# A change to a kernel

A Trainium2 kernel in Tile. Each change is traced through the code before it is run; then its result is given, and at the end why.

## The inputs

From the reference program:

~~~python
D_MODEL = 1024
BATCH = 1
SEQ = 128
DEPTH = 2
DEC_BATCH = 1
DEC_SEQ = 1024
PAST_LEN = 128
GRID_W = 64
N_MIXERS = 2
N_LRU_LAYERS = (DEPTH + 1) // 2
N_SG_LAYERS = DEPTH // 2
LRU_WIDTH = (4 * D_MODEL // 3) // 128 * 128
LRU_HEADS = LRU_WIDTH // 128
LRU_BLOCK = LRU_WIDTH // LRU_HEADS
LRU_C = 8.0
CONV_W = 4
CHUNK = 128
SG_WIDTH = 2 * D_MODEL
SG_GROUPS = 8
SG_GROUP_DIM = SG_WIDTH // SG_GROUPS
N_EXPERTS = 16
EC_FACTOR = 2
EXPERT_FF = D_MODEL
RMS_EPS = 1e-6
POS_BASE = 10000.0
kernel_name = 'hybrid_rglru_sgmlp_ec_diffusion_step'
~~~

The reference program's inputs, by name, type and shape:

~~~text
x_prompt: float32 [1, 128, 1024]
x_sample: float32 [1, 1024, 1024]
state_lru: float32 [1, 1, 2, 1280]
c: float32 [1, 1024]
c_ctx: float32 [1024]
norm1_g: float32 [2, 1024]
norm2_g: float32 [2, 1024]
w_mod: float32 [2, 1024, 6144]
b_mod: float32 [2, 6144]
lru_w_in: float32 [1, 1024, 2560]
lru_conv_w: float32 [1, 4, 1280]
lru_conv_b: float32 [1, 1280]
lru_w_a: float32 [1, 2, 10, 128, 128]
lru_b_a: float32 [1, 2, 1280]
lru_w_x: float32 [1, 2, 10, 128, 128]
lru_b_x: float32 [1, 2, 1280]
lru_lam: float32 [1, 2, 1280]
lru_w_out: float32 [1, 1280, 1024]
sg_w_in: float32 [1, 1024, 4096]
sg_norm_g: float32 [1, 2048]
sg_w_s: float32 [1, 8, 128, 128]
sg_b_s: float32 [1, 8, 128]
sg_w_out: float32 [1, 2048, 1024]
moe_router: float32 [2, 1024, 16]
moe_w_gate: float32 [2, 16, 1024, 1024]
moe_w_up: float32 [2, 16, 1024, 1024]
moe_w_down: float32 [2, 16, 1024, 1024]
final_norm_g: float32 [1024]
~~~

## The kernel

This version passes the check below. Parts that the changes do not touch are left out, as marked.

~~~python
import math
from contextlib import ExitStack
from itertools import islice
import concourse.bass as bass
import concourse.tile as tile
from concourse import mybir
from concourse._compat import with_exitstack
F32 = mybir.dt.float32
F32R = mybir.dt.float32r
BF = mybir.dt.bfloat16
F16 = mybir.dt.float16
I32 = mybir.dt.int32
# ... lines 13 to 15 left out
PSUM = bass.MemoryType.PSUM
DRAM = bass.MemoryType.DRAM
D = 1024
NS = 1024
NP = 128
P = 128
KD = D // P
# ... lines 23 to 27 left out
NE = 16
FF = 1024
CAPS = 128
CAPP = 16
NCH = 9
W = 1158
WP = W // 3
PCOL = 1027
EPS = 1e-6
UP, DOWN = 2.0 ** 12, 2.0 ** -4
@with_exitstack
def tile_trunk(
    ctx: ExitStack,
    tc: tile.TileContext,
    x_prompt, x_sample, state_lru, c, c_ctx, norm1_g, norm2_g, w_mod, b_mod,
    lru_w_in, lru_conv_w, lru_conv_b, lru_w_a, lru_b_a, lru_w_x, lru_b_x, lru_lam, lru_w_out,
    sg_w_in, sg_norm_g, sg_w_s, sg_b_s, sg_w_out,
    moe_router, moe_w_gate, moe_w_up, moe_w_down, final_norm_g,
    k_ident, k_before, k_slot, k_row, k_pick, k_col, k_sel, k_tok, k_bits,
    y_prompt, y_sample, new_state,
):
    nc = tc.nc
    V, A, PE, G, SP = nc.vector, nc.scalar, nc.tensor, nc.gpsimd, nc.sync
    def pool_of(es, name, bufs=1, space=None, side=None):
        kw = {} if space is None else {"space": space}
        if side is not None:
            kw["side"] = side
        return es.enter_context(tc.tile_pool(name=name, bufs=bufs, reuse_waits="tile", **kw))
    cp = ctx.enter_context(tc.tile_pool(name="cp", bufs=1))
    sm = ctx.enter_context(tc.tile_pool(name="sm", bufs=2))
    dp = ctx.enter_context(tc.tile_pool(name="dp", bufs=1, space=DRAM))
    ctx.enter_context(tc.manual_schedule())
    x_d = dp.tile([NS, D], F32, name="x_d")
    xn_d = dp.tile([NS, D], F32, name="xn_d")
    mod_d = dp.tile([DEPTH, 2, D], F32, name="mod_d")
    hg_d = dp.tile([NH - 1, P, NS + NP], F32, name="hg_d")
    v_d = dp.tile([4, NCH, P, 512], F32, name="v_d")
    NK = SGW // P
    mt_d = dp.tile([NCH, 4, P, 4 * P], F32, name="mt_d")
    cond = cp.tile([P, KD, 2], F32, name="cond")
    A.dma_start(cond[:, :, 0], c_ctx.rearrange("(p k) -> p k", k=KD))
    A.dma_start(cond[:, :, 1], c.rearrange("o (p k) -> (o p) k", k=KD))
    ident = cp.tile([P, P], F32, name="ident")
    A.dma_start(ident, k_ident)
    sc = cp.tile([P, KD, 32], F32, name="sc")
    V.memset(sc, 0.0)
    A.activation(sc[:, :, 0:2], cond, AF.Silu)
    before = cp.tile([P, P], BF, name="before")
    slot1 = cp.tile([P, P], BF, name="slot1")
    ones = cp.tile([P, P], BF, name="ones")
    tie = cp.tile([P, P], BF, name="tie")
    zero = cp.tile([P, 1], F32, name="zero")
    V.memset(zero, 0.0)
    half = cp.tile([P, 1], F32, name="half")
    V.memset(half, -0.5)
    V.memset(ones, 1.0)
    sel = cp.tile([P, NE], F32, name="sel")
    bits = cp.tile([P, 15, 3], I32, name="bits")
    tok_c = cp.tile([P, 8, 2], BF, name="tok_c")
    NG, ST = 110, 142
    par = cp.tile([P, 162], F32, name="par")
    def rstd_var(ss, n, width, name):
        v = sm.tile([P, NCH], F32, tag="rs_v", name="rsv" + name)[:, :width]
        V.tensor_scalar(v, ss, 1.0 / n, EPS, op0=OP.mult, op1=OP.add)
        r = sm.tile([P, NCH], F32, tag="rs_r", name="rsr" + name)[:, :width]
        G.tensor_tensor(r, v, half.to_broadcast([P, width]), op=OP.pow)
        return v, r
    def rstd_end(out, v, r, width, name):
        t = sm.tile([P, NCH], F32, tag="rs_t", name="rst" + name)[:, :width]
        V.tensor_mul(t, r, r)
        V.scalar_tensor_tensor(t, t, -0.5, v, op0=OP.mult, op1=OP.mult)
        V.scalar_tensor_tensor(out, t, 1.5, r, op0=OP.add, op1=OP.mult)
    def split(raw, hi, lo):
        A.copy(hi, raw)
        V.tensor_sub(lo, raw, hi)
    wt = cp.tile([P, 1], F32, name="warm")
    def warm(func):
        A.activation(wt, ident[:, 0:1], func)
    NORM = {}
    modc = {}
    state = {}
    class Mod:
        def __init__(self, l, c0, alloc, psum):
            self.l, self.c0, self.alloc, self.psum = l, c0, alloc, psum
# ... lines 112 to 130 stand in the diff
                          start=(k == 0), stop=(k == KD - 1))
        def end(self):
            self.ev = self.b
            V.tensor_add(self.ev, self.ps, self.b)
            for t in range(4):
                c = self.c0 + 512 * t
                if c // D == 2:
                    SP.dma_start(mod_d[self.l, :, c - 2 * D:c - 2 * D + 512], self.ev[32 * t:32 * t + 2, :])
        def cols(self):
            a0 = self.c0 // D
            pt = self.psum(f"modT{self.id}").rearrange("p (q r) -> p q r", q=4)
            for q in range(4):
                PE.transpose(pt[:, q], self.ev[:, P * q:P * (q + 1)], ident)
            for a in (a0, a0 + 1):
                if a == 2:
                    continue
                t = modc[self.l, a] = cp.tile([P, 2, KD], F32, name=f"modc{self.l}_{a}")
                for h in range(2):
                    r = 32 * (2 * (a - a0) + h)
                    V.tensor_copy(t[:, :, 4 * h:4 * h + 4], pt[:, :, r:r + 2].rearrange("p q m -> p m q"))
    def norm_cols(l, i):
        a = 0 if i == 1 else 3
        s = cp.tile([P, 2, KD], F32, name=f"ns_{l}_{i}")
        for m in range(2):
            V.scalar_tensor_tensor(s[:, m], modc[l, a + 1][:, m], 1.0, par[:, NG + 16 * (i - 1) + 8 * l:][:, :KD],
                                   op0=OP.add, op1=OP.mult)
        NORM[l, i] = s, modc[l, a]
    def gate_row(l, m, pool, n=None):
        cs = slice(0, D) if n is None else slice(512 * n, 512 * (n + 1))
        t = pool.tile([P, cs.stop - cs.start], F32, tag="g1", name=f"g1_{l}_{m}_{n}", bufs=1 if n is None else 2)
        SP.dma_start(t, mod_d[l, m:m + 1, cs].broadcast_to([P, cs.stop - cs.start]))
        return t
    class Pos:
        def __init__(self, pool):
            self.pick = pool.tile([16, NS], F32R, name="pick")
            G.dma_start(self.pick, k_pick)
            row = pool.tile([16, 512], F32, name="row")
            SP.dma_start(row, k_row)
            self.hi = pool.tile([16, 512], F32R, name="row_hi")
            self.lo = pool.tile([16, 512], F32R, name="row_lo")
            split(row, self.hi, self.lo)
            self.col = pool.tile([P, 512], F32, name="col")
            SP.dma_start(self.col, k_col)
        def mul(self, ch, ps):
            PE.matmul(ps, self.pick[:, rows(ch)], self.hi, start=True, stop=False)
            PE.matmul(ps, self.pick[:, rows(ch)], self.lo, start=False, stop=True)
        def add(self, xt, ps):
            V.tensor_add(xt[:, 0:512], xt[:, 0:512], ps)
            V.tensor_add(xt[:, 512:], xt[:, 512:], self.col)
    def rows(ch):
        return slice(ch * P, (ch + 1) * P)
    def conds(ch):
        return 1 if ch < 8 else 0
    def load_router(l, pool):
        rt = pool.tile([P, KD, 32], F32, name=f"rt{l}", bufs=1)
        G.memset(rt, 0.0)
        G.dma_start(rt[:, :, 0:NE], moe_router[l].rearrange("(k p) e -> p k e", p=P))
        return rt
    class Post:
        def __init__(self, l, pool, pspool, carry, alloc, apart=False):
            self.l, self.pool, self.ps, self.alloc, self.apart = l, pool, pspool, alloc, apart
            if apart:
                self.g1 = gate_row(l, 1, pool, 0)
                self.ss0 = sm.tile([P, NCH], F32, tag="ssx", name=f"ss0{l}", bufs=1)
            else:
                self.g1 = gate_row(l, 1, pool)
            self.rt = load_router(l, pool)
            self.lg = carry.tile([P, NCH, NE], F32, name=f"lg{l}")
            self.xnp = carry.tile([P, D], F32, tag="xnp", name=f"xnp{l}")
            self.xt, self.xn, self.hT, self.half = {}, {}, {}, {}
        def fetch(self, ch):
            if ch < 8:
                xt = self.xt[ch] = self.alloc("xt", f"pxt{self.l}_{ch}")
                SP.dma_start(xt, x_d[rows(ch), :])
        def fetch_half(self, ch):
            if ch < 8:
                xt = self.xt[ch] = self.pool.tile([P, 512], F32, tag="xh", name=f"pxh{self.l}_{ch}", bufs=2)
                SP.dma_start(xt, x_d[rows(ch), 0:512])
        def first_half(self, ch, yps):
            xt = self.xt.pop(ch)
# ... lines 211 to 213 left out
            if ch < 8:
                G.dma_start(x_d[rows(ch), 0:512], xt)
        def residual(self, ch, n, yps):
            l, xt = self.l, self.xt[ch]
            if ch not in self.half:
                self.half[ch] = (self.alloc("yt", f"pyt{l}_{ch}"),
                                 sm.tile([P, 2], F32, tag="ss2", name=f"pss{l}_{ch}"))
# ... lines 221 to 229 left out
            G.dma_start(x_d[rows(ch), new], xt[:, new])
            s1 = sm.tile([P, 1], F32, tag="ss", name=f"psum{l}_{ch}")
            V.tensor_add(s1, self.ss0[:, ch:ch + 1] if self.apart else ss[:, 0:1], ss[:, 1:2])
            r = sm.tile([P, 1], F32, tag="rstd", name=f"prstd{l}_{ch}")
# ... lines 234 to 236 left out
            G.dma_start(xn_d[rows(ch), :], t)
        def last(self, yps):
            l, xt, t = self.l, state["x8"], self.xnp
            g1 = self.g1 if self.apart else gate_row(l, 0, self.pool)
            ss = sm.tile([P, 2], F32, tag="ss2", name=f"pss{l}_8")
            s1, r, v, rr = (sm.tile([P, 1], F32, tag="last", name=f"last{l}_{i}", bufs=4) for i in range(4))
            cs = slice(0, 512), slice(512, 1024)
            def take():
                for n in sorted(yps):
                    A.copy(t[:, cs[n]], yps[n])
# ... lines 247 to 262 left out
        def turn(self, ch):
            l, m, xn = self.l, conds(ch), self.xn.pop(ch)
            s, sh = NORM[l, 2]
            hT = self.hT[ch] = self.alloc("hT", f"hT{l}_{ch}").rearrange("p (k t) -> p k t", k=KD)
            for h in range(2):
                ps = self.ps.tile([P, 4, P], F32, tag="tr", name=f"ptr{l}_{ch}_{h}")
                for k in range(4):
                    PE.transpose(ps[:, k], xn[:, P * (4 * h + k):P * (4 * h + k + 1)], ident)
                for k in range(4):
                    j = 4 * h + k
                    if h == 1 and (ch == 7 or self.apart and ch < 8):
                        V.tensor_scalar(hT[:, j], ps[:, k], s[:, m, j:j + 1], sh[:, m, j:j + 1],
                                        op0=OP.mult, op1=OP.add)
                    else:
                        A.activation(hT[:, j], ps[:, k], AF.Identity, bias=sh[:, m, j:j + 1], scale=s[:, m, j:j + 1])
# ... lines 278 to 280 left out
        def logits_mul(self, ch):
            l, hT = self.l, self.hT.pop(ch)
            self.pl = self.ps.tile([P, P], F32, tag="misc", name=f"pl{l}_{ch}", bufs=1)
            for h in range(2):
                for q in range(4):
                    PE.matmul(self.pl[32 * q:32 * q + 32, :], self.rt[:, 4 * h + q, :], hT[:, 4 * h + q, :],
# ... lines 287 to 298 left out
    def softmax(l, lg, af, ex):
        mx = sm.tile([P, 8], F32, tag="mx", name=f"mx{l}")
        V.tensor_reduce(mx, lg, axis=AX.X, op=OP.max)
        V.tensor_tensor(ex, lg, mx[:, :, None].to_broadcast([P, 8, NE]), op=OP.subtract)
        A.activation(ex, ex, AF.Exp)
        V.tensor_reduce(mx, ex, axis=AX.X, op=OP.add)
        V.reciprocal(mx, mx)
        V.tensor_tensor(af, ex, mx[:, :, None].to_broadcast([P, 8, NE]), op=OP.mult)
    class Route:
        def __init__(self, l, post, keep, pool, pspool, wide):
# ... lines 309 to 314 left out
            self.pt = keep.tile([P, KD, NE * CAPP], F32, name=f"pt{l}")
# ... lines 316 to 326 left out
        def room(self, name, shape, dt, bufs=1):
# ... lines 328 to 345 left out
        def finish(self):
# ... lines 347 to 350 left out
            pp = self.ps.tile([P, 2, 8, NE], F32, tag="tr", name=f"pre{l}")
# ... lines 352 to 394 left out
        def slots(self, e, ps):
            s = sm.tile([P, 5], F32, tag="sls", name=f"sls{self.l}_{e}")
# ... lines 397 to 399 left out
        def weigh(self):
            l, lg = self.l, self.post.lg[:, 8]
            self.mx = sm.tile([P, 2], F32, tag="mxp", name=f"mxp{l}")
            self.pe = sm.tile([P, NE], F32, tag="exp", name=f"exp{l}")
# ... lines 404 to 406 left out
        def share(self):
            V.reciprocal(self.mx[:, 1:2], self.mx[:, 1:2])
            V.tensor_scalar_mul(self.af[:, 8], self.pe, self.mx[:, 1:2])
            self.big = sm.tile([P, 2, NE], F32, tag="big", name=f"big{self.l}", bufs=1)
# ... lines 411 to 414 left out
        def spread(self, q):
# ... lines 416 to 419 left out
            for i in range(4):
                A.activation(d[:, i], ps[:, P * i:P * (i + 1)], AF.Identity, bias=self.big[:, 1, 4 * q + i:4 * q + i + 1])
        def halve(self):
            xnp = self.post.xnp.rearrange("t (k p) -> t k p", p=P)
            self.xh, self.xl = (self.room(n, [P, KD, P], F32R) for n in ("xph", "xpl"))
            A.copy(self.xh, xnp)
# ... lines 426 to 431 left out
        def slots_prompt(self):
# ... lines 433 to 435 left out
            rk = sm.tile([P, NE], F32, tag="rk", name=f"rk{self.l}")
# ... lines 437 to 446 left out
        def prompt_keep(self, j):
            sh2, s2 = NORM[self.l, 2][1], NORM[self.l, 2][0]
            ps = self.ptp.pop(j)
            for i in range(2):
                k = 2 * j + i
                if j % 2:
                    V.tensor_scalar(self.pt[:, k], ps[:, i], s2[:, 0, k:k + 1], sh2[:, 0, k:k + 1], op0=OP.mult, op1=OP.add)
                else:
                    A.activation(self.pt[:, k], ps[:, i], AF.Identity, bias=sh2[:, 0, k:k + 1], scale=s2[:, 0, k:k + 1])
        def weights(self):
            self.og = self.room("og", [P, NE, CAPP], F32)
            V.tensor_tensor(self.og, self.oh.bitcast(F32), self.af[:, 8, :, None].to_broadcast([P, NE, CAPP]), op=OP.mult)
            self.ogT = self.ps.tile([P, 4, P], F32, tag="tr", name=f"ogT{self.l}")
# ... lines 460 to 473 left out
                f()
            post.logits(7)
            y8[10]()
            post.gather(7)
            self.start()
            for f in y8[11:15]:
                f()
            D, R = self.within, self.after = [[] for _ in range(15)], [[] for _ in range(15)]
            for i, f in enumerate(y8[15:]):
                R[i // 2].append(f)
            s = (len(y8) - 16) // 2
            v = self.v = s + 3
            R[s].append(take)
            R[v - 1].append(squares)
            D[v].append(var)
            D[v + 1].append(norm)
            R[v + 2].append(lambda: post.turn(8))
            D[v + 3].append(lambda: self.inform(0))
            R[v + 3].append(self.halve)
            D[v + 4].append(lambda: self.inform(1))
            R[v + 4].append(lambda: post.logits_mul(8))
            D[v + 5].append(lambda: post.logits_keep(8))
            R[v + 5].append(lambda: post.gather_mul(8))
            D[v + 6] += [lambda: post.gather_keep(8), self.weigh]
            D[v + 7].append(self.share)
            for q in range(4):
                R[v + 7 + q // 2].append(lambda q=q: self.spread(q))
            for r in range(v + 9, 15):
                D[r].append(lambda: self.ranks(1))
            self.rounds(0, 3)
    def lru_mixer(carry_of):
        es = ExitStack()
        kp = pool_of(es, "l0k")
        fin = kp.tile([P, 20], F32, name="fin")
        sp4 = kp.tile([P, 20], F32, name="sp4")
        sp8n = kp.tile([P, 20], F32, name="sp8n")
        eh = ExitStack()
        wp = pool_of(eh, "l0w", side="right")
        win = lru_w_in[0].rearrange("(k p) n -> p k n", p=P)
        raw, ready, graw = {}, {}, {}
        order = [(1, 0), (1, 1)] + [b for h in range(1, NH - 1) for b in ((1, h + 1), (0, h - 1))]
        order += [(0, NH - 2), (0, NH - 1)]
        to_load, to_split = list(order), list(order)
        def load_w():
            if to_load:
                kind, h = b = to_load.pop(0)
                raw[b] = wp.tile([P, KD, P], F32, tag="wraw", name=f"win{kind}_{h}", bufs=2)
                SP.dma_start(raw[b], win[:, :, kind * LW + P * h:kind * LW + P * (h + 1)])
        def split_w(copy=A.copy, eng=V):
            if to_split:
                kind, h = b = to_split.pop(0)
                wh = wp.tile([P, KD, P], F32R, tag="whi", name=f"wh{kind}_{h}", bufs=2)
                wl = wp.tile([P, KD, P], F32R, tag="wlo", name=f"wl{kind}_{h}", bufs=2)
                copy(wh, raw[b])
                eng.tensor_tensor(wl, raw.pop(b), wh, op=OP.subtract)
                ready[b] = wh, wl
                load_w()
        def load_g(h):
            if h < NH:
                g = graw[h] = wp.tile([P, 4, P], F32, tag="graw", name=f"gr{h}", bufs=1)
                for d in range(2):
                    SP.dma_start(g[:, 2 * d], lru_w_a[0, d, h])
                    SP.dma_start(g[:, 2 * d + 1], lru_w_x[0, d, h])
        def split_g(h, eng=V):
            gh = wp.tile([P, 4, P], F32R, tag="ghi", name=f"gh{h}", bufs=1)
            gl = wp.tile([P, 4, P], F32R, tag="glo", name=f"gl{h}", bufs=1)
            A.copy(gh, graw[h])
            eng.tensor_tensor(gl, graw.pop(h), gh, op=OP.subtract)
            load_g(h + 1)
            return gh, gl
        e1, ef = ExitStack(), ExitStack()
        pp = pool_of(e1, "l0p")
        fp = pool_of(ef, "l0f", side="right")
        ps1 = pool_of(ef, "l0ps1", 1, PSUM)
        pos = Pos(fp)
        def wm_tile(name):
            return wp.tile([P, D], F32, tag="wm", name=name, bufs=4)
        mod0 = Mod(0, 0, wm_tile, lambda name: ps1.tile([P, 512], F32, tag="mod", name=name))
        hT = pp.tile([P, KD, NS + NP], F32, name="hT0")
        xs = {}
# ... lines 554 to 559 stand in the diff
            mod0.load(k)
        for _ in range(2):
            load_w()
        load_g(0)
        pr = [fp.tile([P, P], F32, name=f"pr{i}") for i in range(2)]
        for i, a, b, src in (
            (0, 0, 40, lru_conv_w[0].rearrange("k (h p) -> (k h) p", p=P)),
            (0, 40, 50, lru_conv_b[0].rearrange("(h p) -> h p", p=P)),
            (0, 50, 70, lru_b_a[0].rearrange("d (h p) -> (d h) p", p=P)),
            (0, 70, 90, lru_b_x[0].rearrange("d (h p) -> (d h) p", p=P)),
            (0, 90, 110, lru_lam[0].rearrange("d (h p) -> (d h) p", p=P)),
            (1, 0, 16, norm1_g.rearrange("l (k p) -> (l k) p", p=P)),
            (1, 16, 32, norm2_g.rearrange("l (k p) -> (l k) p", p=P)),
            (1, 32, 52, state_lru[0, 0].rearrange("d (h p) -> (d h) p", p=P)),
        ):
            A.dma_start(pr[i][a:b], src)
        cf = [pp.tile([P, P], F32, name=f"cf{i}") for i in range(2)]
        SP.dma_start(cf[0], k_before)
        SP.dma_start(cf[1], k_slot)
        SP.dma_start(sel, k_sel)
        SP.dma_start(bits, k_bits)
        tokf = pp.tile([P, 8, 2], F32, name="tokf")
        SP.dma_start(tokf, k_tok)
        ssx = sm.tile([P, NCH], F32, tag="ssx", name="ssx", bufs=1)
        rx = sm.tile([P, NCH], F32, tag="rx", name="rx", bufs=1)
# ... lines 585 to 611 stand in the diff
                for ch in g:
                    if ch < 8:
                        pos.add(xs[ch], pe.pop(ch))
            if i > 0:
                h = groups[i - 1]
                var[h[0]] = rstd_var(ssx[:, h[0]:h[-1] + 1], D, len(h), f"0_{h[0]}")
# ... lines 618 to 631 stand in the diff
        q = [fp.tile([P, 20], F32, name=f"sp_{i}") for i in range(4)]
        A.activation(q[0], lam, AF.Abs)
        A.activation(q[0], q[0], AF.Exp, scale=-1.0)
        V.tensor_scalar_add(q[1], q[0], 2.0)
        V.reciprocal(q[1], q[1])
        V.tensor_mul(q[0], q[0], q[1])
        V.tensor_mul(q[1], q[0], q[0])
        V.memset(q[2], 2.0 / 17.0)
        for i in range(7, -1, -1):
            V.tensor_mul(q[2], q[2], q[1])
            V.tensor_scalar_add(q[2], q[2], 2.0 / (2 * i + 1))
        V.tensor_mul(q[2], q[2], q[0])
        V.tensor_scalar(q[3], lam, -1.0, 0.0, op0=OP.mult, op1=OP.max)
# ... lines 645 to 651 stand in the diff
        norm_cols(0, 1)
        s1, sh1 = NORM[0, 1]
        split_w(eng=G)
        ef.close()
        hp = pool_of(eh, "l0h", side="right")
        hi = [hp.tile([P, W], F32R, name=f"hn_hi{k}") for k in range(KD)]
        lo = [hp.tile([P, W], F32R, name=f"hn_lo{k}") for k in range(KD)]
        hn = {}
        def modulated(u):
            if u >= 3 * KD:
                return
            i, k = divmod(u, KD)
            a0, a1 = WP * i, WP * (i + 1)
            t = hn[u] = pp.tile([P, WP], F32, tag="hn", name=f"hn{i}_{k}", bufs=6)
            if i == 2:
                for a in (NS, NS + 3 + NP):
                    G.memset(t[:, a - a0:a - a0 + 3], 0.0)
            for c, a, n, m in ((0, 0, NS, 1), (NS, PCOL, NP, 0)):
                b0, b1 = max(a, a0), min(a + n, a1)
                if b0 >= b1:
                    continue
                f = dict(bias=sh1[:, m, k:k + 1], scale=s1[:, m, k:k + 1])
                src = hT[:, k, b0 + c - a:b1 + c - a]
                if k % 2:
                    A.activation(t[:, b0 - a0:b1 - a0], src, AF.Identity, **f)
                else:
                    V.tensor_scalar(t[:, b0 - a0:b1 - a0], src, f["scale"], f["bias"], op0=OP.mult, op1=OP.add)
        modulated(0)
        modulated(1)
        for u in range(3 * KD):
            if u % 2 == 0:
                modulated(u + 2)
            i, k = divmod(u, KD)
            cs = slice(WP * i, WP * (i + 1))
            split(hn.pop(u), hi[k][:, cs], lo[k][:, cs])
            if u % 2 == 0:
                modulated(u + 3)
            if u == 3:
                split_w(G.tensor_copy, G)
        gg = split_g(0, G)
        V.tensor_copy(before, cf[0])
        V.tensor_scalar(tie, before, 2.0 ** -60, None, op0=OP.mult)
        V.tensor_copy(slot1, cf[1])
        V.tensor_copy(tok_c, tokf)
        e1.close()
        tp = pool_of(es, "l0t")
        e2 = ExitStack()
        ps2 = pool_of(e2, "l0ps2", 1, PSUM)
        mods = [Mod(l, a * D, wm_tile, lambda name: ps2.tile([P, 512], F32, tag="mod", name=name, bufs=2))
                for l, a in ((0, 2), (0, 4), (1, 0))]
        def h3(name):
            return ps2.tile([P, 3, 512], F32, tag="h3", name=name, bufs=2)
        def product(ps, w, i):
            (wh, wl), cs = w, slice(WP * i, WP * (i + 1))
            for k in range(KD):
                PE.matmul(ps[:, i, 0:WP], wh[:, k], hi[k][:, cs], start=(k == 0), stop=False)
                PE.matmul(ps[:, i, 0:WP], wh[:, k], lo[k][:, cs], start=False, stop=False)
                PE.matmul(ps[:, i, 0:WP], wl[:, k], hi[k][:, cs], start=False, stop=(k == KD - 1))
        def proj(kind, h):
            w, ps = ready.pop((kind, h)), h3(f"pj{kind}_{h}")
            for i in range(3):
                product(ps, w, i)
            return ps
        def flat(t):
            return t.rearrange("p (a b) -> p a b", a=3)
        def tmp(tag, name, bufs=1, dt=F32):
            return tp.tile([P, W if dt != BF else 2 * W], dt, tag=tag, name=name, bufs=bufs)
        def conv(h, ps):
            xp = tp.tile([P, W + 3], F32, tag="xp", name=f"xp{h}")
            G.memset(xp[:, 0:2], 0.0)
            G.memset(xp[:, W + 2:], 0.0)
            A.activation(flat(xp[:, 2:W + 2]), ps[:, :, 0:WP], AF.Identity)
            xc = tmp("xc", f"xc{h}", 2)
            V.tensor_scalar(xc, xp[:, 0:W], par[:, h:h + 1], par[:, 40 + h:41 + h], op0=OP.mult, op1=OP.add)
            for k in range(1, 4):
                V.scalar_tensor_tensor(xc, xp[:, k:k + W], par[:, 10 * k + h:10 * k + h + 1], xc,
                                       op0=OP.mult, op1=OP.add)
            return xc, tmp("xh", f"xh{h}", dt=F32R), tmp("xl", f"xl{h}", dt=F32R)
        def ri(h, d, j, xh, xl, gh, gl):
            ps = h3(f"ri{h}_{d}_{j}")
# ... lines 732 to 738 left out
        def scan(h, d, hv, a, u):
            n = 10 * d + h
            for c0, c1, o, init in ((0, NS, 0, par[:, ST + n:ST + n + 1]), (PCOL, PCOL + NP, NS, 0.0)):
                ops = [hv[:, o:o + c1 - c0], a[:, c0:c1], u[:, c0:c1]]
# ... lines 743 to 773 left out
        class Chain:
            def __init__(self, h):
                self.h, self.ti, self.tr, self.tau, self.ae, self.sq, self.hv = h, {}, {}, {}, {}, {}, {}
            def gates(self, xc, xh, xl, gg):
                h = self.h
                warm(AF.Sigmoid)
                for d in range(2):
                    tr = self.tr[d] = tmp("tr", f"tr{h}_{d}", 2)
                    A.activation(flat(tr), ri(h, d, 0, xh, xl, *gg)[:, :, 0:WP], AF.Sigmoid, bias=par_of(50, d, h))
                    ti = self.ti[d] = tmp("ti", f"ti{h}_{d}", 2)
                    A.activation(flat(ti), ri(h, d, 1, xh, xl, *gg)[:, :, 0:WP], AF.Sigmoid, bias=par_of(70, d, h))
                    V.tensor_mul(ti, ti, xc)
            def tanh(self):
                for d in range(2):
                    self.tau[d] = tmp("tau", f"tau{self.h}_{d}", 2)
                    n = 10 * d + self.h
                    A.activation(self.tau[d], self.tr[d], AF.Tanh, scale=sp4[:, n:n + 1])
            def exp(self):
                for d in range(2):
                    self.ae[d] = tmp("ae", f"ae{self.h}_{d}", 2)
                    n = 10 * d + self.h
                    A.activation(self.ae[d], self.tr[d], AF.Exp, scale=sp8n[:, n:n + 1])
            def sqrt(self):
                for d in range(2):
                    self.sq[d] = tmp("tr", f"sq{self.h}_{d}", 2)
# ... lines 799 to 802 left out
            def less(self):
                for d in range(2):
                    A.activation(self.tau[d], self.tau[d], AF.Identity, scale=-1.0, bias=1.0)
# ... lines 806 to 872 left out
        def load_wo(h):
            if h < NH:
                wor[h] = op_.tile([P, D], F32, tag="wor", name=f"wor{h}", bufs=4)
                SP.dma_start(wor[h], lru_w_out[0, rows(h)])
        def split_wo(h, eng):
# ... lines 878 to 880 left out
            A.copy(wh, wor[h])
            eng.tensor_tensor(wl, wor[h], wh, op=OP.subtract)
            load_wo(h + 4)
        def load_hg(ch, h0=0, h1=9):
            if ch < NCH:
                if h0 == 0:
                    hgs[ch] = tmp("tau", f"hgl{ch}", 2)[:, 0:9 * P].rearrange("p (h t) -> p h t", t=P)
                SP.dma_start(hgs[ch][:, h0:h1], hg_d[h0:h1, :, rows(ch)].rearrange("h p t -> p h t"))
# ... lines 889 to 896 left out
        SP.dma_start(hgs[0][:, 0:8], hg_d[0:8, :, rows(0)].rearrange("h p t -> p h t"))
# ... lines 898 to 909 left out
        SP.dma_start(hg_d[h - 1], hg)
        SP.dma_start(hgs[0][:, 8], hg_d[8, :, rows(0)])
# ... lines 912 to 933 left out
        SP.dma_start(x8, x_prompt[0])
        def alloc(tag, name):
            return tmp({"xt": "xc", "yt": "tr", "hT": "ti"}[tag], name, 2)[:, 0:D]
        post = Post(0, pb, ps3, carry, alloc)
        def ymm(ch, hl, yps, n, h):
            cs = slice(512 * n, 512 * (n + 1))
            wh, wl = whl[h]
            a, b = (x[:, rows(ch)] for x in hg9) if h == NH - 1 else (x[:, h] for x in hl)
# ... lines 942 to 947 left out
        for ch in range(8):
            hl = nxt
            yps = y_of(ch)
            if ch == 0:
# ... lines 952 to 959 left out
                fo = sm.tile([20, P], F32, tag="fo", name="fo", bufs=1)
# ... lines 961 to 989 left out
    def sgu_mixer(carry_of):
# ... lines 991 to 998 left out
        ps1 = pool_of(ew, "l1ps", 2, PSUM)
# ... lines 1000 to 1008 left out
        mods = [Mod(1, a * D, lambda name: wp.tile([P, D], F32, tag="wr", name=name, bufs=4),
                    lambda name: ps1.tile([P, 512], F32, tag="sv", name=name)) for a in (2, 4)]
# ... lines 1011 to 1015 left out
        def pump(freed=0):
            room[0] += freed
            while todo and room[0] >= 1 + (todo[0][0] == "mod"):
# ... lines 1019 to 1025 left out
                if i < 8:
                    c = 512 * (i + 4 if i < 4 else i - 4)
                    SP.dma_start(t, win[:, 2 * r:2 * r + 2, c:c + 512])
                else:
                    SP.dma_start(t, wout[:, 2 * r:2 * r + 2, 512 * (i - 8):512 * (i - 7)])
        def split_w(i, r, eng=V):
# ... lines 1032 to 1039 left out
            A.copy(th, t)
# ... lines 1041 to 1051 left out
        def fetch(ch):
            if ch < 8:
                xs[ch] = kp.tile([P, D], F32, tag="pr", name=f"x1_{ch}", bufs=4)
                SP.dma_start(xs[ch], x_d[rows(ch), :])
        def norm(*chs):
            n = len(chs)
            ss = sm.tile([P, 2], F32, tag="ss2", name=f"ss1_{chs[0]}")
            for i, ch in enumerate(chs):
                A.activation(hi[:, :, rows(ch)], xs[ch].rearrange("p (k t) -> p k t", k=KD), AF.Square,
                             accum_out=ss[:, i:i + 1])
            r = sm.tile([P, 2], F32, tag="rstd2", name=f"rstd1_{chs[0]}")
# ... lines 1063 to 1068 left out
        def turn(ch):
            xt, m = xs.pop(ch), conds(ch)
            tmp = ap.tile([P, KD, P], F32, tag="hnt", name=f"hnt1_{ch}", bufs=1)
            for h in range(2):
                ps = ps1.tile([P, 4, P], F32, tag="tr", name=f"tr1_{ch}_{h}")
                for k in range(4):
                    PE.transpose(ps[:, k], xt[:, P * (4 * h + k):P * (4 * h + k + 1)], ident)
                cs, js = rows(ch), slice(4 * h, 4 * h + 4)
                for k in range(4):
# ... lines 1078 to 1081 left out
                    else:
                        A.activation(tmp[:, j], ps[:, k], AF.Identity, bias=sh1[:, m, j:j + 1], scale=s1[:, m, j:j + 1])
                if h == 0:
                    A.copy(hi[:, js, cs], tmp[:, js])
# ... lines 1086 to 1088 left out
        def uv(i, ch, between):
            cs = rows(ch)
            ps = ps1.tile([P, 512], F32, tag="uv", name=f"uv{i}_{ch}", bufs=3)
# ... lines 1092 to 1102 left out
        def load_gain(i):
            if i < 4:
                gains[i] = piece(f"gain{i}")
                SP.dma_start(gains[i], sg_norm_g[0:1, 512 * i:512 * (i + 1)].broadcast_to([P, 512]))
# ... lines 1107 to 1110 left out
        def load_spatial():
            ws = state["ws"] = kp.tile([P, SGG, P], F32, tag="pr", name="ws", bufs=4)
            SP.dma_start(ws, sg_w_s[0].rearrange("g p q -> p g q"))
            SP.dma_start(bsr, sg_b_s[0])
        def spatial():
            ws = state["ws"]
            for h in range(2):
                ps = ps1.tile([P, 4, P], F32, tag="tr", name=f"wsT{h}")
                for g in range(4):
                    PE.transpose(ps[:, g], ws[:, 4 * h + g], ident)
                A.copy(wsh[:, 4 * h:4 * h + 4], ps)
                V.tensor_sub(wsl[:, 4 * h:4 * h + 4], ps, wsh[:, 4 * h:4 * h + 4])
            ps = ps1.tile([P, SGG], F32, tag="tr", name="bsT")
            PE.transpose(ps, bsr, ident[:SGG, :SGG])
            V.tensor_copy(bs, ps)
        for ch in (0, 1, 2):
# ... lines 1127 to 1168 left out
        def load_v(s):
            if s < NSTEP:
                i, ch = steps[s]
                vs[s] = piece(f"v{i}_{ch}")
                SP.dma_start(vs[s], v_d[i - 4, ch])
# ... lines 1174 to 1179 left out
        def sv(s):
            i, ch = steps[s]
            u, p = us[s], vhl.pop(s)
            ps = ps1.tile([P, 512], F32, tag="sv", name=f"sv{i}_{ch}")
# ... lines 1184 to 1191 left out
        def back(s):
            i, ch = steps[s]
            u = us.pop(s)
            ps = ps1.tile([P, 4, P], F32, tag="tr", name=f"mT{i}_{ch}")
# ... lines 1196 to 1198 left out
            A.copy(mt, ps.rearrange("p a b -> p (a b)"))
            G.dma_start(mt_d[ch, i - 4], mt)
        load_v(0)
        ss = sm.tile([P, NCH], F32, tag="vss", name="vsum")
        V.tensor_reduce(ss, vss, axis=AX.X, op=OP.add)
# ... lines 1204 to 1206 left out
        def load_m(c):
            if c < len(units):
                n, ch, q = units[c]
                mts[c] = piece(f"m{n}_{ch}_{q}")
                SP.dma_start(mts[c], mt_d[ch, q])
# ... lines 1212 to 1215 left out
        for s, (i, ch) in enumerate(steps):
# ... lines 1217 to 1232 left out
        def out_steps(ps, c, js=range(4)):
# ... lines 1234 to 1243 left out
        def y_of(n, ch):
            return ps1.tile([P, 512], F32, tag="uv", name=f"y1_{n}_{ch}", bufs=3)
# ... lines 1246 to 1257 left out
        def alloc(tag, name):
            if tag == "hT":
# ... lines 1260 to 1264 left out
        post = Post(1, pb, ps1, carry, alloc, apart=True)
# ... lines 1266 to 1312 left out
        def wide(name):
            turns[0] += 1
            return ps1.tile([P, 512], F32, name=name, **(dict(tag="sv") if turns[0] % 2 else dict(tag="uv", bufs=3)))
        route = Route(1, post, carry, pb, ps1, wide)
# ... lines 1317 to 1321 left out
    def moe(l, post, route, carry, close):
        es = ExitStack()
        posm, info, pt, ohg, idxs, gs = route.posm, route.info, route.pt, route.ohg, route.idxs, route.gs
# ... lines 1325 to 1332 left out
        def load(m, eng=SP):
            if m >= 6 * NE or m == 5 and eng is SP:
# ... lines 1335 to 1355 left out
        def split_first(n, b):
# ... lines 1357 to 1359 left out
            A.copy(hi, up)
# ... lines 1361 to 1384 left out
        def tokens_a(e):
            ps = psw.tile([P, KD, P], F32, tag="tr", name=f"xgT{l}_{e}")
# ... lines 1387 to 1389 left out
        def tokens_b(e, ps, h):
            if h == 0:
                tmps[e] = mp.tile([P, KD, 144], F32, tag="tmp", name=f"tmp{l}_{e}")
                V.tensor_copy(tmps[e][:, :, P:], pt[:, :, CAPP * e:CAPP * (e + 1)])
            for k in range(4 * h, 4 * h + 4):
# ... lines 1395 to 1397 left out
                else:
                    A.activation(o, ps[h][:, k - 4 * h], AF.Identity, bias=sh2[:, 1, k:k + 1], scale=s2[:, 1, k:k + 1])
        def tokens_c(e, h):
# ... lines 1401 to 1405 left out
            else:
                A.copy(S[e][:, ks, 0:144], tmps[e][:, ks])
            (V if e == 0 else G).tensor_tensor(S[e][:, ks, 144:288], tmps[e][:, ks], S[e][:, ks, 0:144], op=OP.subtract)
        def tokens_d(e, h):
# ... lines 1410 to 1412 left out
            if e == 0:
                A.copy(S16[e][:, ks], tmps[e][:, ks])
# ... lines 1415 to 1430 left out
        ps = [route.ps.tile([P, 4, P], F32, tag="tr", name=f"xgT{l}_0_{h}") for h in range(2)]
# ... lines 1432 to 1463 left out
        def evacuate(n):
# ... lines 1465 to 1469 left out
            A.copy(t, ps[:, :, 144:288])
# ... lines 1471 to 1475 left out
            elif kind == 1:
# ... lines 1477 to 1480 left out
                def hidden():
                    hi = H[e][:, js, 0:144]
                    if j < 3:
                        A.copy(hi, t)
# ... lines 1485 to 1491 left out
            else:
# ... lines 1493 to 1496 left out
                eng.tensor_tensor(pt[:, js, CAPP * e:CAPP * (e + 1)], t[:, :, P:],
                                g2[:, 0, js, None].to_broadcast([P, 2, CAPP]), op=OP.mult)
        def out_a(e, js=range(KD)):
            if js[0] == 0:
                oTT[e] = psw.tile([P, KD, P], F32, tag="tr", name=f"oTT{l}_{e}")
# ... lines 1502 to 1510 left out
        def wide(h, name):
            if h == 0:
                return psw.tile([P, KD, P], F32, tag="tr", name=f"{name}{l}_{h}")
            return psw.tile([P, KD, P], F32, tag="mm", name=f"{name}{l}_{h}", bufs=2)
        def prompt_a(h, between=lambda: None):
            ps = wide(h, "pdT")
            for k in range(KD):
                PE.transpose(ps[:, k], pt[:, k, P * h:P * (h + 1)], ident)
            ps = ps.rearrange("p a b -> p (a b)")
            pd = tp.tile([P, 2, KD * 144], F32R, tag="H", name=f"pd{l}_{h}")
            for n in range(2):
# ... lines 1522 to 1524 left out
                A.copy(pd[:, 0, cs], ps[:, cs])
# ... lines 1526 to 1535 left out
        class Final:
            def __init__(self):
                self.t = {}
                self.ss = sm.tile([P, NCH], F32, tag="vss", name="fss")
                self.s2 = sm.tile([P, 2], F32, tag="ss2", name="fss2")
                self.r = sm.tile([P, NCH], F32, tag="ssx", name="frstd", bufs=1)
# ... lines 1542 to 1549 left out
            def load(self, i):
                if i == 0:
                    self.g = mp.tile([P, D], F32, tag="xg", name="gain")
                    SP.dma_start(self.g, bass.AP(tensor=final_norm_g.tensor, offset=final_norm_g.offset, ap=[[0, P], [1, D]]))
                t = self.t[i] = wp.tile([P, 4, D], F32, tag="raw", name=f"fin{i}", bufs=5)
                if i < 2:
                    for h in range(2):
                        r = 512 * i + 256 * h
                        SP.dma_start(t[:, 2 * h:2 * h + 2], x_d[r:r + 256, :].rearrange("(c p) d -> p c d", p=P))
# ... lines 1559 to 1569 left out
            def scale(self, eng, *chs):
                for ch in chs:
                    x, r = self.x(ch), self.r[:, ch:ch + 1]
                    if eng is A:
# ... lines 1574 to 1576 left out
                    SP.dma_start(y_sample[0, rows(ch)], x)
# ... lines 1578 to 1580 left out
            def norm(self, ch):
                x = self.x(ch)
                V.scalar_tensor_tensor(x, x, self.r[:, ch:ch + 1], self.g, op0=OP.mult, op1=OP.mult)
                SP.dma_start(y_sample[0, rows(ch)], x)
# ... lines 1585 to 1589 left out
            def end(self):
# ... lines 1591 to 1611 left out
                SP.dma_start(y_prompt[0], x8)
# ... lines 1613 to 1685 left out
_INS = ['x_prompt', 'x_sample', 'state_lru', 'c', 'c_ctx', 'norm1_g', 'norm2_g', 'w_mod', 'b_mod',
# ... lines 1687 to 1690 left out
def _constants():
# ... lines 1692 to 1701 left out
    return {
        "k_ident": np.eye(P, dtype=f),
        "k_before": (n[:, None] < n[None, :]).astype(f),
        "k_slot": np.broadcast_to((n + 1).astype(f), (P, P)).copy(),
# ... lines 1706 to 1710 left out
        "k_bits": np.broadcast_to(bits, (P, 15, 3)).copy(),
# ... lines 1712 to 1732 left out
~~~

## The check

Each version is built for the chip and then run in the instruction-level simulator with its race detector on. The run must end, and the outputs must be finite and agree with the reference within bounds. A version can fail by a data race, a semaphore race, a deadlock, NaN or inf, wrong values, a read of memory that it has not written, or a refusal by the build. The simulator fills memory that was never written with NaN and refuses most reads of bytes that still belong to an earlier tile. Tile gives a tile its slot at its first write; tiles of one tag take their slots in the order in which the code first writes them, while other ready work may be reordered; a deadlock over slots is found when the kernel is built.

## Change 1, to the kernel above

~~~diff
--- before.py
+++ after.py
@@ -112,19 +112,22 @@
             self.id = f"{l}_{c0 // D}"
             self.src = w_mod[l].rearrange("(p k) n -> p k n", k=KD)
             self.wt = {}
-            self.ps = None
+            self.ps = self.b = None
+        def bias(self):
+            self.b = sm.tile([P, 512], F32, tag="modb", name=f"modb{self.id}", bufs=1)
+            G.memset(self.b, 0.0)
+            for t in range(4):
+                c = self.c0 + 512 * t
+                SP.dma_start(self.b[32 * t:32 * t + 2, :], b_mod[self.l:self.l + 1, c:c + 512].broadcast_to([2, 512]))
         def load(self, k):
             self.wt[k] = [self.alloc(f"wm{self.id}_{k}_{i}") for i in range(2)]
             for i, t in enumerate(self.wt[k]):
                 SP.dma_start(t, self.src[:, k, self.c0 + D * i:self.c0 + D * (i + 1)])
         def mul(self, k):
             if self.ps is None:
+                if self.b is None:
+                    self.bias()
                 self.ps = self.psum(f"mod{self.id}")
-                self.b = sm.tile([P, 512], F32, tag="modb", name=f"modb{self.id}", bufs=1)
-                G.memset(self.b, 0.0)
-                for t in range(4):
-                    c = self.c0 + 512 * t
-                    SP.dma_start(self.b[32 * t:32 * t + 2, :], b_mod[self.l:self.l + 1, c:c + 512].broadcast_to([2, 512]))
             wt = self.wt.pop(k)
             for t in range(4):
                 PE.matmul(self.ps[32 * t:32 * t + 32, :], sc[:, k, :], wt[t // 2][:, 512 * (t % 2):512 * (t % 2 + 1)],
@@ -554,6 +557,7 @@
         for ch in range(NCH):
             xs[ch] = (fp if ch == 8 else pp).tile([P, D], F32, name=f"x{ch}")
             SP.dma_start(xs[ch], x_prompt[0] if ch == 8 else x_sample[0, rows(ch)])
+        mod0.bias()
         for k in range(KD):
             if k == 2:
                 mod0.alloc = lambda name: fp.tile([P, D], F32, name=name)
@@ -585,27 +589,26 @@
         junk = fp.tile([P, D], F32, name="junk")
         groups = ((0, 1), (2, 3), (4, 5), (6, 7, 8))
         pe, var = {}, {}
-        MUL = {3: 0, 5: 1, 6: 2, 8: 3}
+        MUL = {5: 0, 7: 1, 8: 2}
         def place(g):
             for ch in g:
                 if ch < 8:
-                    pe[ch] = ps1.tile([P, 512], F32, tag="pos", name=f"pos{ch}", bufs=4)
+                    pe[ch] = ps1.tile([P, 512], F32, tag="pos", name=f"pos{ch}", bufs=3)
                     pos.mul(ch, pe[ch])
         def turned(g):
             cs, n = slice(g[0], g[-1] + 1), len(g)
             rstd_end(rx[:, cs], *var.pop(g[0]), n, f"0_{g[0]}")
             for ch in g:
                 xt = xs[ch]
-                diag = fp.tile([P, P], F32, tag="diag", name=f"diag{ch}", bufs=2)
+                diag = fp.tile([P, P], F32, tag="diag", name=f"diag{ch}", bufs=4)
                 V.tensor_scalar_mul(diag, ident, rx[:, ch:ch + 1])
-                ps = ps1.tile([P, KD, P], F32, tag="tr", name=f"tr0_{ch}")
+                ps = ps1.tile([P, KD, P], F32, tag="tr", name=f"tr0_{ch}", bufs=2)
                 for k in range(KD):
                     PE.matmul(ps[:, k], xt[:, P * k:P * (k + 1)], diag, start=True, stop=True)
-                A.copy(hT[:, :, rows(ch)], ps)
+                (A.copy if ch % 2 else V.tensor_copy)(hT[:, :, rows(ch)], ps)
                 if ch in MUL:
                     mod0.mul(MUL[ch])
         place(groups[0])
-        place(groups[1])
         for i in range(len(groups) + 1):
             if i < len(groups):
                 g = groups[i]
@@ -618,14 +621,14 @@
             if i < len(groups):
                 for ch in g:
                     A.activation(junk, xs[ch], AF.Square, accum_out=ssx[:, ch:ch + 1])
-                if i + 2 < len(groups):
-                    place(groups[i + 2])
+                if i + 1 < len(groups):
+                    place(groups[i + 1])
             if i > 0:
                 turned(groups[i - 1])
         for ch in range(8):
             SP.dma_start(x_d[rows(ch), :], xs[ch])
         for i, a, n in ((0, 0, 110), (1, 110, 52)):
-            pt = ps1.tile([P, 512], F32, tag="pos", name=f"prT{i}", bufs=4)[:, :n]
+            pt = ps1.tile([P, 512], F32, tag="pos", name=f"prT{i}", bufs=3)[:, :n]
             PE.transpose(pt, pr[i][:n], ident[:n, :n])
             V.tensor_copy(par[:, a:a + n], pt)
         lam = par[:, 90:110]
@@ -645,7 +648,7 @@
         V.tensor_add(q[2], q[2], q[3])
         V.tensor_scalar_mul(sp4, q[2], 4.0)
         V.tensor_scalar_mul(sp8n, q[2], -8.0)
-        for k in range(4, KD):
+        for k in range(3, KD):
             mod0.mul(k)
         mod0.end()
         mod0.cols()
~~~

### Trace

1. The hunks, in order.
 - `Mod.__init__`: `self.ps = self.b = None`. The bias code moves into `bias()`, covering `sm` tag `modb` (1 slot), one GpSimd memset and four SP loads. `mul` calls it only if `self.b is None`.
 - `lru_mixer`: `mod0.bias()` after the `xs` loads, before the weight loads.
 - `MUL` changes from {3:0, 5:1, 6:2, 8:3} to {5:0, 7:1, 8:2}.
 - PSUM tag `pos` goes from 4 to 3 slots, for `pos{ch}` and `prT{i}`. Tag `tr` goes from 1 slot to 2. SBUF tag `diag` goes from 2 to 4.
 - The evacuation into `hT` alternates: odd ch on ScalarE, even ch on VectorE.
 - `place(groups[1])` before the loop is gone. Inside, `place(groups[i + 1])` replaces `place(groups[i + 2])`.
 - The tail loop becomes `for k in range(3, KD)`.

2. PSUM space in `ps1`. `mod` is [P,512] F32, 2048 bytes, one bank with one slot. `pos` is one bank with 3 slots. `tr` is [P, 8, 128] F32, 4096 bytes, two banks with 2 slots. The sum is 1 + 3 + 4 = 8 banks, against 8 on the chip. Before, it was 1 + 4 + 2 = 7. Is another PSUM pool or tag alive here? The lines from `ps1 = pool_of(ef, "l0ps1", 1, PSUM)` to `ef.close()` are all printed and use only these three tags; `modT` shares `mod`. `ps2` opens only after `ef.close()` and itself takes 2 + 2·3 = 8, so a full eight is acceptable. The space closes exactly.

3. SBUF space. `diag` is 512 bytes per partition, so `fp` grows by 1024 bytes. The phase is large, so the total matters.
 - `fp` after the change: pick 4096, row 2048, row_hi 2048, row_lo 2048, col 2048, x8 4096, twelve weight tiles for k = 2..7 at 4096 = 49152, pr 1024, junk 4096, diag 2048, sp_ 4·80 = 320. The sum is 73024.
 - `pp`: hT 36864, x0..x7 32768, cf 1024, tokf 64, hn 6·1544 = 9264, in all 79984. `wp`: 24576 + 6144 + 16384 = 47104.
 - With `cp` and `sm` the total comes near 208 KiB, and some of their tiles are left out. However, the pool that replaces `fp` on the same right side is `hp`, which holds 16 tiles of 1158·4 = 4632 bytes, or 74112. `wp` and `pp` are still open then: `wp` is in `eh`, like `hp`, and `e1.close()`, which closes `pp`, comes later.
 
 Thus 73024 < 74112 with the same neighbours, and `hp` fits already in the passing kernel. Rounding the four 80-byte tiles up to 128 adds only 192 bytes. The growth stays below the existing peak.

4. `bias()` moved forward. Who writes `b`, and is it before its read? `G.memset(self.b, 0.0)` covers all 128 partitions, then four SP loads fill rows 32t and 32t+1. The first read is `V.tensor_add(self.ev, self.ps, self.b)` in `end()`. Tile orders memset, loads and add through the tile. SP now waits earlier for the GpSimd memset; the printed GpSimd work shortly before it is the `k_pick` load, which depends on no later SP work. `half` and `zero` are VectorE memsets, unrelated. No cycle.

5. `modb` has one slot. mod0 claims it early; do others compete? `mods` are built after `e1.close()` with `b` None, so their first `mul` runs `bias()`, as before at the same point. `self.ev = self.b` keeps mod0's slot until `cols()` transposes from it, which precedes `ef.close()`. The new order inside `mul`, `bias()` then `self.psum(...)`, changes nothing, since a slot is taken at first write: memset for one, matmul for the other, in different memories.

6. k order for mod0. In `turned`: ch 5 gives k = 0, ch 7 gives 1, ch 8 gives 2. The tail gives 3, 4, 5, 6, 7. Each of 0..7 occurs once, with `start=(k == 0)` first and `stop=(k == KD - 1)` last. `self.wt.pop(k)` finds each k, because the load loop runs over all eight. k = 0, 1 use the four `wm` slots; the rest have their own `fp` tiles, so no weight load waits for a delayed `mul`. The `tr` matmuls that lie between touch other banks, and `first_mm` clears only its own bank by the Trainium skill's PSUM page, so the open `mod` sum survives.

7. `place` sequence with three `pos` slots. Does any matmul wait for an add that sits behind it?
 - Before the loop: pos0 in slot 0, pos1 in slot 1.
 - i = 0: adds 0, 1; squares; then pos2 takes the empty slot 2 and pos3 takes slot 0 after add 0. No `turned`.
 - i = 1: adds 2, 3, both placed; `rstd_var` for group 0; then pos4 takes slot 1 after add 1, pos5 slot 2 after add 2; then `turned` group 0.
 - i = 2: adds 4, 5; pos6 slot 0 after add 3, pos7 slot 1 after add 4; `turned` group 1.
 - i = 3: adds 6, 7; squares 6, 7, 8; `i + 1 < 4` is false; `turned` group 2.
 - i = 4: variance of the last group and `turned` (6, 7, 8).
 - After the loop: prT0 slot 2 after add 5, prT1 slot 0 after add 6.

 Every awaited add is issued before the matmul that needs it and, on VectorE, ahead of anything that waits for that matmul. `pe.pop(ch)` always finds its key. Channel 8 is skipped by `if ch < 8`.

8. `turned` on three engines. VectorE for ch 0: diag0, then the copy that waits for PE's eight matmuls of tr0. PE for tr0 needs diag0, already before the copy on VectorE, and pos4 and pos5, shown above to need only adds 1 and 2. Ch 1: diag1 on VectorE, PE into `tr` slot 1, ScalarE copies. Ch 2 (at i = 2) reuses slot 0 after VectorE's copy 0; ch 3 slot 1 after ScalarE's copy 1. Last, ch 8 takes slot 0 after copy 6 on VectorE, which precedes diag8 there. diag4 reuses diag0's slot after tr0. All waits point backwards in code order; no cycle.

9. Does the VectorE copy race or break an operand rule? Its source is PSUM F32, [P, 8, 128], 4-byte dtype; its destination is `hT[:, :, rows(ch)]`, F32 SBUF, same shape. There is one PSUM input, which the PSUM page allows for VectorE. PE at that time may write the other `tr` slot, two different banks, and ScalarE reads only odd channels' slots, so no two engines share a bank without the tile dependency. Columns of `hT` are disjoint by ch. `modulated` reads all of `hT` later through tracked dependencies.

10. `x_d` stores and later users of `xs`: unchanged, after both adds. `rx` and `ssx` columns keep their group slices; `rstd_var` for a group follows that group's squares by one trip, as before. `mod` with one slot: `modT` is written only after `end()` reads the sum, and PE's transposes also need `ev` from that add. Backwards again.

11. Weighing. No place leaves an open fault. The riskiest new access is the two-slot `tr` evacuated by VectorE under an exactly full PSUM; it closes by 1 + 3 + 4 = 8 banks and by diag and copy standing in order on VectorE. The remaining doubt is the unprinted `cp` and `sm` total, bounded by `hp` being larger than `fp`. The forecast is a pass.

Verdict before the run: it passes the check (chance of passing: 91 in 100).

### Result

The version passed the check.

## Why change 1 passed

A near version deadlocked:

~~~text
DeadlockException: Deadlock detected!
Tile pos7_245 (needed by I-246, InstMatmult from kernel.py::178) is waiting for a slot of tag 'pos' of pool 'l0ps1' (bufs=3); all of that tag's slots are held by pos4_226, pos5_229, pos6_242.
If the tiles on a line above must be live at the same time, raise bufs= for their tag or give some of them another tag.
  line 1733, in kernel: with _tile.TileContext(nc) as tc:
~~~

From that version to this one:

~~~diff
--- before.py
+++ after.py
@@ -610,5 +610,4 @@
                     mod0.mul(MUL[ch])
         place(groups[0])
-        place(groups[1])
         for i in range(len(groups) + 1):
             if i < len(groups):
@@ -623,6 +622,6 @@
                 for ch in g:
                     A.activation(junk, xs[ch], AF.Square, accum_out=ssx[:, ch:ch + 1])
-                if i + 2 < len(groups):
-                    place(groups[i + 2])
+                if i + 1 < len(groups):
+                    place(groups[i + 1])
             if i > 0:
                 turned(groups[i - 1])
~~~

The pass hinges on `pos` having 3 slots while VectorE evacuates even `tr` tiles. With `place(groups[i + 1])`, the matmuls queued on PE before `turned(groups[0])` at i = 1 are pos4 and pos5. They need the slots freed by adds 1 and 2, which VectorE has already been given. At i = 2, pos6 and pos7 need adds 3 and 4, and `pos.add(xs[ch], pe.pop(ch))` for channel 4 stands earlier in that same trip.

In the near version `place(groups[1])` ran before the loop and `place(groups[i + 2])` queued pos6 and pos7 at i = 1. There pos7 needs the slot of pos4, whose add comes only at i = 2. Before that add, VectorE has the copy of tr0. That copy waits for tr0's matmuls, which stand behind pos7 on PE. The message names pos7 waiting while pos4, pos5 and pos6 hold the slots; the rest of the ring, through the copy, is read from the code and likely.

The deciding rule, from code and message: a slot's release must not stand behind the instruction that waits for it, across the PE and VectorE orders. The original kernel was protected by 4 slots (pos7 then needs add 3) and by `A.copy` alone evacuating `tr`.

On a chip. No chip run of this version is shown, and a pass in the simulator leaves that open.

The trace in hindsight. The forecast was right. Step 7 decided it by pairing each `pos` tile with the add that frees its slot, and step 8 joined that to the VectorE copy of tr0 ("shown above to need only adds 1 and 2"). The recount agrees: 1 + 3 + 4 = 8 banks, 73024 bytes for `fp`, 74112 for `hp`. Step 3 could not add up `cp` and `sm`, partly left out, and relied on the bound by `hp`; the result settles that doubt, since the build found room. It also settles the full eight banks and the early `modb` loads. Step 11 ranked the two-slot `tr` first, though the tighter place was the three-slot `pos`.

To carry over. When a change cuts the slots of a PSUM tag and also moves an evacuation to the engine that frees those slots, check for each tile placed ahead that its freeing instruction stands before any copy that waits for matmuls queued behind that tile.
